# A change to a kernel

A Trainium2 kernel in raw Bass. Each change is traced through the code before it is run; then its result is given, and at the end why.

## The inputs

From the reference program:

~~~python
D_MODEL = 1024
BATCH = 1
SEQ = 512
DEPTH = 1
MIX_WIDTH = D_MODEL
GLA_HEADS = 4
GLA_DV = MIX_WIDTH // 2 // GLA_HEADS
GLA_DK = GLA_DV // 2
GLA_GATE_RANK = 16
GLA_GATE_NORM = 16.0
GLA_CHUNK = 64
SWA_HEAD_DIM = 64
SWA_Q_HEADS = MIX_WIDTH // 2 // SWA_HEAD_DIM
SWA_KV_HEADS = 2
SWA_BLOCK = 128
SWA_WINDOW = 128
REL_BUCKETS = 32
REL_MAX_DIST = 128
D_FF = 4 * D_MODEL
NORM_EPS = 1e-6
COL_SIZES = (
    GLA_HEADS * GLA_DK,
    GLA_HEADS * GLA_DK,
    GLA_HEADS * GLA_DV,
    GLA_HEADS * GLA_DV,
    2 * GLA_GATE_RANK,
    SWA_Q_HEADS * SWA_HEAD_DIM,
    SWA_KV_HEADS * SWA_HEAD_DIM,
    SWA_KV_HEADS * SWA_HEAD_DIM,
)
IN_COLS = int(sum(COL_SIZES))
SPLITS = [int(s) for s in np.cumsum(COL_SIZES)[:-1]]
DEPTH_2 = 2
HEAD_DIM = 64
Q_HEADS = 8
KV_HEADS = 2
GROUP = Q_HEADS // KV_HEADS
ATTN_WIDTH = Q_HEADS * HEAD_DIM
KV_WIDTH = KV_HEADS * HEAD_DIM
WINDOW = 128
BLOCK = 128
POOL_WIDTH = D_MODEL - ATTN_WIDTH
POOL_WINDOWS = (2, 4, 8, 16)
CONV_K = 31
def setup_inputs(seed=0):
    out = dict(first_inputs(seed))
    for name, value in second_inputs(seed + 1).items():
        if name != "x":
            out[name + "_2"] = value
    return out
def setup_inputs(seed=0):
    import zlib
    import numpy as np
    out = dict(_drawn_inputs(seed))
    spreads = {}
    factors = {'gla_norm': 2.888,
     'swa_sink': 64.0,
     'norm_mix_post': 2.937,
     'norm_mlp_pre': 10.244,
     'norm_mlp_post': 13.203,
     'a_sinks_2': 24.874,
     'c_dw_b_2': 15.511,
     'c_ln_b_2': 48.02,
     'pre_norm_2': 2.671,
     'post_norm_2': 11.351,
     'b_pool_scale_2': 3.141,
     'c_ln_g_2': 18.327}
    for name, (base, spread) in spreads.items():
        noise = np.random.default_rng([zlib.crc32(name.encode()), seed]).standard_normal(out[name].shape)
        drawn = base * np.exp(spread * noise) if base else spread * noise
        out[name] = __import__('jax').numpy.asarray(drawn.astype(out[name].dtype))
    for name, factor in factors.items():
        out[name] = (out[name] * factor).astype(out[name].dtype)
    return out
~~~

## The kernel

This version passes the check below. Parts that the changes do not touch are left out, as marked.

~~~python
import numpy as np
import concourse.bass as bass
from concourse import mybir
from contextlib import ExitStack
F32 = mybir.dt.float32
F32R = mybir.dt.float32r
I32 = mybir.dt.int32
ALU = mybir.AluOpType
ACT = mybir.ActivationFunctionType
AX = mybir.AxisListType
P = 128
TOK = 512
NBLK = TOK // P
D = 1024
KT = D // P
CW = 256
# ... lines 17 to 24 left out
STEPS = NBLK * 4
# ... lines 26 to 31 left out
PAIRED = 5
# ... lines 33 to 41 left out
TURN_AB = {0: 0, 1: 1, 3: 2, 4: 3}
# ... lines 43 to 45 left out
C_WIN, C_WOUT, C_UP0, C_DN0, C_UP1, C_DN1 = 0, 10, 14, 22, 30, 38
C_AIN, C_ABOUT, C_CAB, C_COUT, C_END = 46, 55, 59, 71, 75
E_WOUT, E_UP0, E_DN0, E_UP1, E_DN1 = 19, 27, 43, 51, 67
E_AIN, E_ABOUT, E_CAB, E_COUT = 75, 93, 101, 125
# ... lines 50 to 83 left out
MIX1_LOADS, MIX2_LOADS = 5, 4
# ... lines 85 to 96 left out
def block_kernel(nc, a, out):
    ctx = ExitStack()
    with ctx:
# ... lines 100 to 109 left out
        raw = sb("raw", [P, 2, KT, CW])
        w_hi = sb("w_hi", [P, 2, KT, CW], F32R)
        w_lo = sb("w_lo", [P, 2, KT, CW], F32R)
# ... lines 113 to 208 left out
        vacc = cA("vacc", [P, 2, TOK])
# ... lines 210 to 221 left out
        hi_done = sem("hi_done")
        lo_done = sem("lo_done")
# ... lines 224 to 240 left out
        mix1_in = sem("mix1_in")
# ... lines 242 to 257 left out
        sink_set = sem("sink_set")
# ... lines 259 to 263 left out
        pT_done = sem("pT_done")
# ... lines 265 to 303 left out
        mix2_in = sem("mix2_in")
# ... lines 305 to 315 left out
        prod_done = sem("prod_done")
# ... lines 317 to 319 left out
        conv_step = sem("conv_step")
# ... lines 321 to 337 left out
        def attention_unit(k, work):
            steps = [("qk", k)] if k < STEPS else []
            steps += [("transpose", k - 1)] if 1 <= k <= STEPS else []
            steps += [("softmax", k)] if k < STEPS else []
            steps += [("turn", (k - 2) // 4)] if k >= 5 and k % 4 == 1 else []
            return steps + work + ([("pv", k - 1)] if 1 <= k <= STEPS else [])
        def half_tiles(c):
            return [("tile", c, j, h) for j in range(2) for h in range(2)]
        def first_steps(c):
            return [("pair", c), ("evacuate", c, 0), ("evacuate", c, 1), ("split", c + 2),
                    ("evacuate", c + 1, 0), ("evacuate", c + 1, 1), ("split", c + 3),
                    ("tile", c + 2, 0), ("tile", c + 2, 1)]
        def mixer1_steps():
            steps = first_steps(0)
            steps += [("keys_values", 0), ("split", 4), ("tile", 3, 1)]
            k = 0
            for c in (4, 5, 6, 7, 8):
                for m, half in enumerate(half_tiles(c)[:2 if c == 8 else 4]):
# ... lines 356 to 362 left out
                    if 4 <= k <= 16:
                        if k >= 7 and k % 3 == 1:
                            work.append(("gla_keys", (k - 7) // 3))
                        if k <= 15:
                            work.append((("gla_gate", "gla_decay", "gla_scaled")[(k - 4) % 3], (k - 4) // 3))
# ... lines 368 to 376 left out
        def mixer2_steps():
            steps = first_steps(C_AIN)
            steps += [("keys_values", 1)]
            k = 0
            for c in (49, 50, 51, 52, 53):
                for m, half in enumerate(half_tiles(c)):
# ... lines 383 to 391 left out
                    steps += attention_unit(k, work) if k < STEPS + 2 else work
                    k += 1
            steps += [("attention_gate", 0)]
            steps += [("split", 55), ("tile", 54, 0), ("tile", 54, 1), ("pool_out", 0)]
# ... lines 396 to 399 left out
        LG, PT, SM, SINK, BIAS = (lg1, lg2), (pT1, pT2), (sm1, sm2), (sink1, sink2), (bias1, bias2)
        OQ = (oq1, oq2)
        QH, KH, KX, VT, VTOK, OO = (qs1, q2), (k1, k2), (k1x, k2x), (v1, v2), (v1_tok, v2_tok), (o1, o2)
        def o_tile(layer, hp):
            return (4 if layer == 0 else 0) + hp
# ... lines 405 to 407 left out
        def mixer_tile(c, j):
# ... lines 409 to 411 left out
            return E_AIN + 2 * (c - C_AIN) + j, 2 + j if c == C_AIN + 1 else j
        @block.sync
        def _(sp):
            def wait_slot(c):
                if isinstance(c, int) and c < 2:
                    return
                sp.wait_ge(lo_done, c - 1)
            def load(slot, w, n0, rows0=0, width=CW):
                rows = w[rows0:rows0 + D, :].rearrange("(k p) n -> p k n", p=P)
                for kk in (slice(0, KT // 2), slice(KT // 2, KT)):
                    sp.dma_start(raw[:, slot, kk, 0:width], rows[:, kk, bass.ds(n0, width)])\
# ... lines 423 to 436 left out
            for half in range(2):
                cu, cd = (C_UP0, C_DN0) if half == 0 else (C_UP1, C_DN1)
# ... lines 439 to 443 left out
            for i in range(9):
                wait_slot(C_AIN + i)
                load((C_AIN + i) % 2, a["a_w_in_2"][0], i * CW)
# ... lines 447 to 449 left out
            with sp.Fori(0, 2) as i:
                for s in range(TURN_CHUNKS):
                    slot = (C_CAB + s) % 2
                    wait_slot(i * TURN_CHUNKS + (C_CAB + s))
# ... lines 454 to 456 left out
                    for g in range(2):
                        sp.dma_start(raw[:, slot, :, g * P:(g + 1) * P],
                                     ab_cols[:, :, bass.ds(i * (TURN_TILES * P) + (g * D + TURN_AB[s] * P), P)])\
# ... lines 460 to 467 left out
        def _(pe):
# ... lines 469 to 472 left out
            def w_tiles(slot, k, j):
                return w_hi[:, slot, k, j * P:(j + 1) * P], w_lo[:, slot, k, j * P:(j + 1) * P]
# ... lines 475 to 478 left out
            def project_pair(c, e, n, order=range(KT), between={}):
                if e:
                    pe.wait_ge(evac_done, e)
                order = list(order)
                def part(i, k, s):
                    if i == 0:
                        pe.wait_ge(lo_done, c + s + 1)
                    if s == 0 or i >= PAIRED:
                        pe.wait_ge(act_lo_done, 8 * n + i + 1)
                    for j in range(2):
                        last = mm3(acc[:, 2 * s + j, :], *w_tiles((c + s) % 2, k, j),
                                   act_hi[:, k, :], act_lo[:, k, :], i == 0, i == KT - 1)
                        if i == KT - 1:
                            last.then_inc(tile_done[j], 1)
                for i in range(PAIRED):
                    if i in between:
                        between[i]()
                    for s in range(2):
                        part(i, order[i], s)
                for s in range(2):
                    if PAIRED + s in between:
                        between[PAIRED + s]()
                    for i in range(PAIRED, KT):
                        part(i, order[i], s)
            def project_chunks(c, e, order=range(KT)):
                for s in range(2):
                    pe.wait_ge(lo_done, c + (s + 1))
# ... lines 506 to 528 left out
            def token_sums(n):
                pe.wait_ge(sqsum_done, 7 * (n + 1))
                pe.matmul(ps7[:, :], ones[:, :], sq_sum[:, :], start=True, stop=False)
                pe.wait_ge(sq_done, 8 * (n + 1))
                pe.matmul(ps7[:, :], ones[:, :], sq[:, 1, :], start=False, stop=True).then_inc(rsum_done, 1)
            last_in_bank = {}
            def mixer_tile_pe(c, j, half=None):
# ... lines 536 to 543 left out
                if j == 0 or c == 3:
                    pe.wait_ge(lo_done, c + 1)
# ... lines 546 to 548 left out
                for k in ks:
                    if c == 3:
                        wh, wl = w_hi[:, 1, k, 0:P], w_lo[:, 1, k, 0:P]
# ... lines 552 to 577 left out
                pe.wait_ge(vtok_done, layer + 1)
                if turns:
                    pe.wait_ge(o_done, turns)
                if values:
                    pe.wait_ge(vatok_done, values)
                if gates:
                    pe.wait_ge(gx_done, gates)
            def mixer_step_pe(layer, step, at):
                what, i = step[0], step[1]
                if what == "tile":
                    mixer_tile_pe(*step[1:])
# ... lines 589 to 595 stand in the diff
                        pe.wait_ge(bias1_in, 2 * 16)
                        for h in range(8):
                            if h >= 2:
                                pe.wait_ge(bias1_done, h - 1)
                            pe.matmul(psT[:, h % 2, 0:BAND1], flip[:, :], hankel[:, h, :], start=True, stop=True)\
                              .then_inc(bias1_ps, 1)
                    pe.wait_ge(evac_done, 6 if layer == 0 else E_AIN + 6)
                    pe.wait_ge(r_done, 1 if layer == 0 else 5)
                    for b in range(NBLK):
                        last = pe.transpose(ps7[:, b * P:(b + 1) * P], VT[layer][:, b * P:(b + 1) * P], ident[:, :])
                    last.then_inc(vT_done, 1)
                elif what == "qk":
                    n, hp, k = i // 4, i % 4, 16 * layer + i
# ... lines 609 to 613 left out
                    for j in range(2):
                        keys = KH[layer] if hp // 2 == j else KX[layer]
                        h64 = slice(64 * j, 64 * j + 64)
                        last = pe.matmul(acc[:, 2 + j, 0:len(kbs) * P], QH[layer][h64, hp, n * P:(n + 1) * P],
                                         keys[h64, kbs[0] * P:(kbs[-1] + 1) * P], start=True, stop=True)
                    last.then_inc(qk_done, 1)
                elif what == "transpose":
# ... lines 621 to 625 left out
                    for b in range(len(kbs)):
                        for j in range(2):
                            last = pe.transpose(psTf[:, (2 * b + j) * P:(2 * b + j + 1) * P],
                                                LG[layer][:, i % 2, j, 1 + b * P:1 + (b + 1) * P], ident[:, :])
                    last.then_inc(pT_done, 1)
                elif what == "pv":
                    n, hp, k = i // 4, i % 4, 16 * layer + i
                    g = hp // 2
# ... lines 634 to 647 left out
                elif what == "turn":
                    pe.wait_ge(oq_done, 16 * layer + 4 * (i + 1))
                    ps7_free(layer, at)
                    for hp in range(4):
                        last = pe.transpose(ps7[:, hp * P:(hp + 1) * P], OQ[layer][:, hp, :], ident[:, :])
# ... lines 653 to 659 left out
                elif what == "gla_gate":
                    d, t = i % 2, i // 2
                    if i == 0:
                        pe.wait_ge(mix1_in, 16 * MIX1_LOADS)
# ... lines 664 to 673 left out
                elif what == "gla_dS":
                    pe.wait_ge(kst_done, 4)
                    pe.wait_ge(vatok_done, 4)
                    pe.wait_ge(pTs_done, STEPS)
                    pe.wait_ge(logits_done, STEPS)
# ... lines 679 to 726 left out
                elif what == "pool_out":
                    pe.wait_ge(mix2_in, 16 * MIX2_LOADS)
                    pe.wait_ge(o_done, 8)
                    pe.wait_ge(vtok_done, 2)
                    for g in range(4):
                        pe.wait_ge(pooled_done, g + 1)
                        dst = (ps6[:, :], ps7[:, :], psT[:, 0, :], psT[:, 1, :])[g]
                        pe.matmul(dst, pw[:, g, :], pooled[:, g, :], start=True, stop=True).then_inc(yb_ps, 1)
            for at, step in enumerate(STEPS_OF[0]):
                mixer_step_pe(0, step, at)
            order = (4, 5, 6, 7, 0, 1, 2, 3)
            c_par = 0
            pe.wait_ge(Am_done, 8)
# ... lines 740 to 746 stand in the diff
                        project_chunks(i * 2 + (C_UP0 + 2), i * 4 + (E_UP0 + 4))
                else:
                    with pe.Fori(0, 4) as i:
                        project_chunks(i * 2 + C_UP1, i * 4 + E_UP1)
                c0, e0 = (C_DN0, E_DN0) if half == 0 else (C_DN1, E_DN1)
                with pe.Fori(0, 2) as i:
                    for pair in range(2):
                        for kg in range(2):
                            pe.wait_ge(hlo_done, HID * half + 8 * (kg + 1))
                            pe.wait_ge(lo_done, i * 4 + (c0 + 2 * pair + kg + 1))
                            for j in range(2):
# ... lines 758 to 763 left out
                                last.then_inc(tile_done[j], 1)
            token_sums(3)
            for at, step in enumerate(STEPS_OF[1]):
                mixer_step_pe(1, step, at)
            c_par = C_ABOUT
            project_pair(C_ABOUT, E_ABOUT, 4)
            project_chunks(C_ABOUT + 2, E_ABOUT + 4)
            token_sums(5)
            c_par = C_CAB
            pe.wait_ge(taps_in, 16)
            for k in range(KT):
# ... lines 775 to 781 stand in the diff
                pe.wait_ge(conv_step, k + 2)
                last = pe.matmul(ps6[:, :], ones[:, :], conv[:, k, :], start=k == 0, stop=k == KT - 1)
            last.then_inc(musum_done, 1)
            for k in range(KT):
                pe.wait_ge(sq_done, 8 * 7 + k + 1)
                pe.matmul(ps7[:, :], ones[:, :], sq[:, k % 2, :], start=k == 0, stop=k == KT - 1)\
                  .then_inc(sqsum_done if k < KT - 1 else rsum_done, 1)
            project_pair(C_COUT, E_COUT, 6)
            project_chunks(C_COUT + 2, E_COUT + 4)
            token_sums(8)
            for f in range(2 * NBLK):
# ... lines 793 to 801 left out
        def _(pool):
# ... lines 803 to 805 left out
            chain.link(pool.memset(relw[32:33, :], -1e30))
            pool.memset(gate_w[:, :, :], 0.0).then_inc(gatew_set, 1)
            pool.wait_ge(gatew_set, 1)
            def sum_squares(n):
                for k in range(KT - 1):
                    pool.wait_ge(sq_done, 8 * n + k + 1)
                    if k == 0:
                        if n >= 1:
                            pool.wait_ge(rsum_done, n)
                        pool.tensor_copy(sq_sum[:, :], sq[:, k % 2, :]).then_inc(sqsum_done, 1)
                    else:
# ... lines 817 to 839 stand in the diff
                    if d == 0:
                        pool.wait_ge(enb_done, i + 1)
                        pool.tensor_tensor(kint(d, t), ka[:, t, :], gx[:, :], ALU.mult).then_inc(kint_done, 1)
                    pool.wait_ge(ek_done, i + 1)
                    pool.tensor_tensor(bb[:, :], ka[:, t, :], gl[:, :], ALU.mult).then_inc(ks_done, 1)
                    if d == 1:
                        pool.wait_ge(ks_done, i + 1)
                        pool.tensor_tensor(kint(d, t), ka[:, t, :], gx[:, :], ALU.mult).then_inc(kint_done, 1)
                elif what == "gla_dS" and i == 0:
                    pool.wait_ge(vtok_done, 1)
                    pool.wait_ge(pv_done, STEPS)
                    pool.memset(Am[:, :, :, :], 0.0).then_inc(Am_set, 1)
                elif what == "pool_window":
                    pool.wait_ge(evac_done, E_AIN + 2 * (5 + i // 2) + i % 2 + 1)
                    if i == 0:
                        pool.wait_ge(upad_set, 1)
                        pool.wait_ge(mix2_in, 16 * MIX2_LOADS)
                    else:
                        pool.wait_ge(pooled_done, i)
                    src = uu[:, i, :]
                    for m in range(i + 1):
                        sh, lo = 1 << m, (2 << m) - 1
                        dst = wsum[:, m % 2, :]
                        chain.link(pool.tensor_tensor(dst[:, lo:], src[:, lo:], src[:, lo - sh:UPAD + TOK - sh], ALU.add))
# ... lines 864 to 878 stand in the diff
            with pool.Fori(0, 2) as i:
                def gated(t):
                    pool.wait_ge(sig_done, i * TURN_TILES + (t + 1))
                    pool.wait_ge(conv_step, i * TURN_TILES + (max(t - 1, 0) + 1))
                    pool.tensor_tensor(glu[:, t % 2, CPAD:], ab[:, 0, :], ab[:, 1, :], ALU.mult).then_inc(glu_done, 1)
                for t in range(TURN_TILES):
# ... lines 885 to 891 stand in the diff
                        if m == 1:
                            pool.wait_ge(conv_step, i * TURN_TILES + (t + 1))
                            pool.tensor_tensor(pacc[:, :], prod[:, (g - 1) % 4, :], prod[:, g % 4, :], ALU.add)\
                                .then_inc(pacc_step, 1)
                        else:
                            pool.wait_ge(pacc_step, i * (TURN_TILES * ADDS) + (ADDS * (t + 1) + m - 1))
                            pool.tensor_tensor(pacc[:, :], pacc[:, :], prod[:, g % 4, :], ALU.add)\
                                .then_inc(pacc_step, 1)
            sum_squares(8)
            pool.wait_ge(r_done, 9)
            for k in range(1, KT, 2):
# ... lines 903 to 906 left out
        def _(act):
# ... lines 908 to 915 left out
            def split(c):
                slot = (c if isinstance(c, int) else c_par) % 2
                if isinstance(c, int):
                    act.wait_ge(raw_ready[slot], 32 * (c // 2 + 1))
                    if c >= 2:
                        act.wait_ge(tile_done[1], c - 1)
                else:
                    act.wait_ge(raw_ready[slot], c * 16 + 16 * (2 - slot))
                    act.wait_ge(tile_done[1], c - 1)
                if isinstance(c, int) and c == 3:
                    act.activation(w_hi[:, slot, :, 0:P], raw[:, slot, :, 0:P], ACT.Copy).then_inc(hi_done, 1)
                else:
                    act.activation(w_hi[:, slot, :, :], raw[:, slot, :, :], ACT.Copy).then_inc(hi_done, 1)
            def square(n, k, src):
                if k >= 2 or (k == 0 and n >= 1):
                    act.wait_ge(sqsum_done, 7 * n + max(k - 1, 0))
                elif n >= 1:
                    act.wait_ge(rsum_done, n)
                act.activation(sq[:, k % 2, :], src, ACT.Square).then_inc(sq_done, 1)
            def token_scale(n, src=None):
                act.wait_ge(rsum_done, n + 1)
                chain.link(act.activation(R[:, :], ps7[:, :], ACT.Ln, bias=eps[:, 0:1], scale=1.0 / D))
                act.activation(R[:, :], R[:, :], ACT.Exp, scale=-0.5).then_inc(r_done, 1)
            def boundary(n, gain):
                for k in range(KT):
                    act.wait_ge(resid_done, 8 * n + k + 1 if n else KT)
                    if n == 0 and k == 1:
                        split(1)
                    act.activation(act_hi[:, k, :], resid[:, k, :], ACT.Copy, scale=vec[:, gain + k:gain + k + 1])\
                       .then_inc(act_hi_done, 1)
                    square((0, 2, 4, 6)[n], k, resid[:, k, :])
            def halves(tensor, order, wait):
                for k in order:
                    wait(act, k)
                    act.activation(act_hi[:, k, :], tensor[:, k, :], ACT.Copy).then_inc(act_hi_done, 1)
            def mixer_step_act(layer, step):
                what, i = step[0], step[1]
                k = 16 * layer + i
                if what in ("split", "split_hi"):
                    split(i)
                elif what == "keys_values":
# ... lines 957 to 959 left out
                    act.wait_ge(evac_done, 6 if layer == 0 else E_AIN + 6)
# ... lines 961 to 965 left out
                elif what == "softmax":
                    w = len(window(layer, i // 4)[0]) * P + 1
                    act.wait_ge(negmax_done, k + 1)
                    for j in range(2):
                        row = LG[layer][:, i % 2, j, 0:w]
                        act.activation(row, row, ACT.Exp, bias=SM[layer][:, i % 2, j, 1:2],
                                       accum_out=SM[layer][:, i % 2, j, 2:3]).then_inc(exp_done, 1)
                elif what == "transpose":
                    w = len(window(layer, i // 4)[0]) * 2 * P
                    act.wait_ge(pT_done, k + 1)
# ... lines 976 to 1017 left out
                elif what == "attention_halves":
                    act.wait_ge(evac_done, E_WOUT)
                    halves(o1, (4, 5), lambda e, k: e.wait_ge(o_done, 4))
                    split(11)
                    halves(o1, (6, 7), lambda e, k: e.wait_ge(o_done, 4))
                elif what == "attention_gate":
                    act.wait_ge(evac_done, E_AIN + 10)
                    for h in range(4):
                        act.activation(ga2[:, h, :], ga2[:, h, :], ACT.Silu).then_inc(silu2_done, 1)
                elif what == "pool_out":
                    act.wait_ge(evac_done, E_ABOUT)
                    halves(o2, (0, 1), lambda e, k: e.wait_ge(ob_done, k + 1))
                    split(56)
                    halves(o2, (2, 3), lambda e, k: e.wait_ge(ob_done, k + 1))
                    for h in range(4):
                        act.activation(gb2[:, h, :], gb2[:, h, :], ACT.Silu).then_inc(silu2_done, 1)
                    exp_ln_tables()
                    halves(o2, (4, 5, 6, 7), lambda e, k: e.wait_ge(ob_done, k + 1))
            def head_scale(h):
                rr = (bb, eb)[h % 2]
                act.wait_ge(ogsum_done, h + 1)
                if h >= 2:
                    act.wait_ge(on_done, h - 1)
                chain.link(act.activation(rr[:, :], (ps6, ps7)[h % 2][:, :], ACT.Ln, bias=eps[:, 0:1], scale=1.0 / P))
                act.activation(rr[:, :], rr[:, :], ACT.Exp, scale=-0.5).then_inc(rr_done, 1)
            split(0)
            act.wait_ge(vec_ps, 1)
            act.activation(vec[:, :], ps7[:, 0:V_N], ACT.Copy).then_inc(vec_done, 1)
            act.wait_ge(vec_done, 1)
            boundary(0, V_PRE1)
            act.wait_ge(relf_ps, 1)
            act.activation(relF[:, :], ps6[0:8, :], ACT.Copy).then_inc(relf_sb, 1)
            act.wait_ge(relf_sb, 1)
            act.dma_start(relF_dram, relF[:, :]).then_inc(relf_out, 16)
            act.wait_ge(relf_out, 16)
            act.dma_start(hankel[:, :, :], bass.AP(relF_dram.tensor, 0, [[1, P], [512, 8], [1, BAND1]]))\
               .then_inc(bias1_in, 16)
            act.dma_start(flip[:, :], a["shapes"][:, 4 * P + TOK + 64:5 * P + TOK + 64]).then_inc(bias1_in, 16)
            act.dma_start(sink1[:, :], bass.AP(a["swa_sink"].tensor, 0, [[0, P], [1, 8]])).then_inc(mix1_in, 16)
            act.dma_start(masks[:, :, :], a["shapes"][:, 2 * P:4 * P].rearrange("p (d n) -> p d n", d=2))\
               .then_inc(mix1_in, 16)
            act.dma_start(restart[:, :], a["shapes"][:, 4 * P:4 * P + TOK]).then_inc(mix1_in, 16)
            act.wait_ge(gatew_set, 1)
            act.dma_start(gate_w[0:16, 0, :], a["w_gate_up_fwd"][0]).then_inc(mix1_in, 16)
            act.dma_start(gate_w[16:32, 1, :], a["w_gate_up_bwd"][0]).then_inc(mix1_in, 16)
# ... lines 1063 to 1071 left out
            def plain_turns(c0, turns, last=True):
                nonlocal c_par
                c_par = c0 + 1
                with act.Fori(0, turns) as i:
                    for s in range(2):
                        c_par = c0 + s + 1
                        split(i * 2 + (c0 + s + 1))
# ... lines 1079 to 1082 left out
            def out_squares(n, c, e):
                for k in range(KT):
                    if k in (0, 2, 4) and c + 2 + k // 2 < C_END:
                        split(c + 2 + k // 2)
                    act.wait_ge(evac_done, e + k + 1)
                    square(n, k, y[:, k, :])
                if c + 5 < C_END:
                    split(c + 5)
# ... lines 1091 to 1094 left out
            for half in range(2):
                cu, cd = (C_UP0, C_DN0) if half == 0 else (C_UP1, C_DN1)
                peeled = half == 0
                m0 = HID * half
                e_off = (E_UP0 if half == 0 else E_UP1 - HID)
# ... lines 1100 to 1108 left out
                if half == 0:
                    for s in range(2):
                        if s == 0:
                            split(cu + 2)
# ... lines 1113 to 1117 left out
                with act.Fori(0, 4 - first) as i:
                    for s in range(2):
                        c_par = cu + s + 1
                        split(i * 2 + (cu + 2 * first + s + 1))
# ... lines 1122 to 1126 left out
                else:
                    for p in range(4):
                        split(cd + 2 * p + 1)
                        split(cd + 2 * p + 2)
# ... lines 1131 to 1133 left out
                    split(C_AIN + 1)
            token_scale(3)
            act.dma_start(sink2[:, :], bass.AP(a["a_sinks_2"].tensor, 0, [[0, P], [1, 8]])).then_inc(mix2_in, 16)
            act.dma_start(bias2[:, :, :], a["alibi"]).then_inc(mix2_in, 16)
            act.dma_start(pw[:, :, :], a["b_pool_w_2"][0].rearrange("g c d -> c g d")).then_inc(mix2_in, 16)
            act.dma_start(wcnt[:, :, :], a["shapes"][:, 4 * P + TOK:4 * P + TOK + 64]
                          .rearrange("p (g n) -> p g n", g=4)).then_inc(mix2_in, 16)
# ... lines 1141 to 1143 left out
                mixer_step_act(1, step)
            out_squares(5, C_ABOUT, E_ABOUT)
            token_scale(5)
            act.dma_start(tap_rows[:, :], a["c_dw_w_2"][0, :, 0, :]).then_inc(taps_in, 16)
            act.wait_ge(taps_ps, 1)
            act.activation(taps[:, :, :], ps6[:, 0:KT * TAPS].rearrange("p (k t) -> p k t", k=KT), ACT.Copy)\
               .then_inc(taps_done, 1)
            boundary(3, V_PRE2B)
            token_scale(6)
            with act.Fori(0, 2) as i:
                for t in range(TURN_TILES):
# ... lines 1155 to 1164 stand in the diff
                            act.wait_ge(glu_done, i * TURN_TILES + (t + 2))
                            act.wait_ge(tapw_done, i * 2 + 2)
                        g = ACT_TAPS * t + m - 4
                        act.wait_ge(pacc_step, i * (TURN_TILES * ADDS)
                                    + (ADDS * (g // ACT_TAPS + 1) + max(1, g % ACT_TAPS)))
                        act.activation(prod[:, (g + 4) % 4, :], glu[:, t % 2, DVE_TAPS + m:DVE_TAPS + m + TOK],
                                       ACT.Copy, scale=tapw[:, t, DVE_TAPS + m:DVE_TAPS + m + 1])\
                           .then_inc(prod_done, 1)
            act.wait_ge(evac_done, E_COUT)
            act.activation(gate[:, :, :], gate[:, :, :], ACT.Silu).then_inc(gsilu_done, 1)
            exp_ln_tables()
# ... lines 1176 to 1197 left out
        def _(dve):
            chain = Chain(dve, dve_step)
            c_par = 0
            def split(c):
                slot = (c if isinstance(c, int) else c_par) % 2
                cols = slice(0, P) if isinstance(c, int) and c == 3 else slice(0, CW)
                dve.wait_ge(hi_done, c + 1)
                dve.tensor_tensor(w_lo[:, slot, :, cols], raw[:, slot, :, cols],
                                  w_hi[:, slot, :, cols].bitcast(F32), ALU.subtract).then_inc(lo_done, 1)
# ... lines 1207 to 1209 left out
            def lo_of_scaled(n, k, gain):
                dve.wait_ge(act_hi_done, 8 * (0, 2, 3, 5)[n] + k + 1)
                dve.scalar_tensor_tensor(out=act_lo[:, k, :], in0=resid[:, k, :],
                                         scalar=vec[:, gain + k:gain + k + 1],
                                         in1=act_hi[:, k, :].bitcast(F32), op0=ALU.mult, op1=ALU.subtract)\
# ... lines 1215 to 1231 left out
            def lower_halves(tensor, order, n, first):
                for m, k in enumerate(order):
                    dve.wait_ge(act_hi_done, 8 * n + first + m + 1)
                    dve.tensor_tensor(act_lo[:, k, :], tensor[:, k, :], act_hi[:, k, :].bitcast(F32), ALU.subtract)\
                       .then_inc(act_lo_done, 1)
            def mixer_tile_dve(c, j):
# ... lines 1238 to 1240 left out
                if c == C_AIN and j == 0:
# ... lines 1242 to 1259 left out
                else:
                    i, t = (c - C_AIN) // 2, 2 * ((c - C_AIN) % 2) + j
                    m = c - C_AIN
# ... lines 1263 to 1273 left out
            def mixer_step_dve(layer, step):
                what, i = step[0], step[1]
                k = 16 * layer + i
                if what in ("split", "split_lo"):
                    split(i)
                elif what in ("tile", "evacuate"):
                    if step[3:] != (0,):
                        mixer_tile_dve(step[1], step[2])
                elif what == "softmax":
                    n, hp = i // 4, i % 4
                    kbs, b0 = window(layer, n)
                    w = len(kbs) * P
# ... lines 1286 to 1296 stand in the diff
                    dve.wait_ge(logits_done, k + 1)
                    dve.wait_ge(sink_set, k + 1)
                    chain.link(dve.tensor_reduce(sm[:, :, 0], lg[:, :, 0:1 + w], AX.X, ALU.max))
                    dve.tensor_scalar(sm[:, :, 1], sm[:, :, 0], -1.0, None, ALU.mult).then_inc(negmax_done, 1)
                elif what == "pv":
                    dve.wait_ge(exp_done, 2 * (k + 1))
                    sm = SM[layer][:, i % 2, :, :]
                    chain.link(dve.reciprocal(sm[:, :, 3:4], sm[:, :, 2:3]))
                    dve.wait_ge(pv_done, k + 1)
                    if i % 4 == 0 and k >= 4:
                        dve.wait_ge(oT_done, k // 4)
# ... lines 1308 to 1317 left out
                elif what == "gla_decay":
# ... lines 1319 to 1321 left out
                    chain.link(dve.scalar_tensor_tensor(out=gx[:, :], in0=gx[:, :], scalar=0.0, in1=gl[:, :],
                                                        op0=ALU.min, op1=ALU.subtract))
                    if i == 0:
                        dve.wait_ge(mix1_in, 16 * MIX1_LOADS)
# ... lines 1326 to 1332 left out
                    dve.tensor_tensor(gl[:, :].rearrange("p (n c) -> p n c", c=GLA_C),
                                      b3[:, :, end:end + 1].to_broadcast([P, NCH, GLA_C]), b3, ALU.subtract)\
                       .then_inc(dk_done, 1)
                elif what == "gla_scaled":
# ... lines 1337 to 1375 left out
                elif what == "attention_halves":
                    lower_halves(o1, (4, 5), 1, 0)
                    split(11)
                    lower_halves(o1, (6, 7), 1, 2)
                elif what == "pooled":
                    dve.wait_ge(wsum_done, i + 1)
                    dve.scalar_tensor_tensor(out=pooled[:, i, :], in0=wsum[:, i % 2, UPAD:], scalar=1.0 / POOLW[i],
                                             in1=uu[:, i, UPAD:], op0=ALU.mult, op1=ALU.subtract)\
# ... lines 1384 to 1390 left out
                elif what == "pool_out":
                    lower_halves(o2, (0, 1), 4, 0)
                    split(56)
# ... lines 1394 to 1398 left out
                        dve.scalar_tensor_tensor(out=o2[:, 4 + g, :], in0=src, scalar=vec[:, V_PSC + g:V_PSC + g + 1],
                                                 in1=gb2[:, g, :], op0=ALU.mult, op1=ALU.mult).then_inc(ob_done, 1)
                        if g >= 1:
                            lower_halves(o2, (3 + g,), 4, 3 + g)
                    lower_halves(o2, (7,), 4, 7)
            def gla_normed(h):
                dve.wait_ge(rr_done, h + 1)
                dve.tensor_tensor(o1[:, h, :], o1[:, h, :], (bb, eb)[h % 2][:, :], ALU.mult).then_inc(on_done, 1)
            def out_tiles(c, e):
                for k in range(KT):
                    if k in (0, 2, 4) and c + 2 + k // 2 < C_END:
# ... lines 1410 to 1417 stand in the diff
                dve.wait_ge(xT_done, m + 1)
                dve.tensor_copy(resid[:, 4 * g:4 * g + 4, b * P:(b + 1) * P],
                                acc[:, m % 4, :].rearrange("p (k n) -> p k n", k=4)).then_inc(resid_done, 1)
            dve.wait_ge(vec_done, 1)
# ... lines 1422 to 1429 stand in the diff
            gla_normed(2)
            gla_normed(3)
            for h in range(4):
                dve.wait_ge(silu_done, h + 1)
                if h == 0:
                    dve.wait_ge(on_done, 4)
                dve.scalar_tensor_tensor(out=o1[:, h, :], in0=o1[:, h, :], scalar=vec[:, V_GN:V_GN + 1],
                                         in1=ga[:, h, :], op0=ALU.mult, op1=ALU.mult).then_inc(og_gated, 1)
                if h >= 1:
                    lower_halves(o1, (h - 1,), 1, 4 + h - 1)
            lower_halves(o1, (3,), 1, 7)
# ... lines 1441 to 1449 left out
            for half in range(2):
                cu, cd = (C_UP0, C_DN0) if half == 0 else (C_UP1, C_DN1)
                eu, ed = (E_UP0, E_DN0) if half == 0 else (E_UP1, E_DN1)
                first = 1 if half == 0 else 0
                if half == 0:
                    split(cu + 2)
                    for m in range(4):
                        up_tile(m % 2, m, cu + m // 2, eu + m, m, None, m - 1 if m >= 2 else None)
                        dve.wait_ge(hhi_done, m + 1)
                        dve.tensor_tensor(hid_lo[:, m, :], zq[:, m % 2, :], hid_hi[:, m, :].bitcast(F32), ALU.subtract)\
                           .then_inc(hlo_done, 1)
                with dve.Fori(0, 4 - first) as i:
                    for s in range(2):
                        c_par = cu + s + 1
                        split(i * 2 + (cu + 2 * first + s + 1))
                        for j in range(2):
# ... lines 1466 to 1469 left out
                            dve.tensor_tensor(hid_lo[:, bass.ds(mh, 1), :], zq[:, j:j + 1, :],
                                              hid_hi[:, bass.ds(mh, 1), :].bitcast(F32), ALU.subtract)\
                               .then_inc(hlo_done, 1)
                with dve.Fori(0, 2) as i:
                    for pair in range(2):
                        for kg in range(2):
                            c_par = cd + kg + 1
                            split(i * 4 + (cd + 2 * pair + kg + 1))
                        for j in range(2):
                            t = i * 4 + (2 * pair + j)
                            dve.wait_ge(tile_done[j], i * 4 + (cd + 2 * pair + 2))
                            yt = y[:, bass.ds(t, 1), :]
                            bank = acc[:, 2 * pair + j:2 * pair + j + 1, :]
                            if half == 0:
# ... lines 1484 to 1490 stand in the diff
            out_tiles(C_ABOUT, E_ABOUT)
# ... lines 1492 to 1499 stand in the diff
                    for j in range(2):
                        dve.wait_ge(tile_done[j], i * TURN_CHUNKS + (c + 1))
                        bank = acc[:, (2 * s + j) % 4:(2 * s + j) % 4 + 1, :]
                        R3 = R[:, :].rearrange("p (a n) -> p a n", a=1)
                        if s in TURN_AB:
                            if j == 0:
                                dve.wait_ge(glu_done, i * TURN_TILES + (TURN_AB[s] + 1))
                            dst = ab[:, j:j + 1, :]
                        else:
                            dst = gate[:, bass.ds(i * 4 + (2 * GATE_AT.index(s) + j), 1), :]
                        dve.tensor_tensor(dst, bank, R3, ALU.mult).then_inc(evac_done, 1)
                dve.wait_ge(prod_done, i * (TURN_TILES * ACT_TAPS) + 1)
                dve.tensor_copy(tapw[:, :, 0:TAPS], taps[:, bass.ds(i * TURN_TILES, TURN_TILES), :])\
                   .then_inc(tapw_done, 1)
                dve.tensor_copy(tapw[:, :, TAPS], vec[:, bass.ds(i * TURN_TILES + V_DWB, TURN_TILES)])\
                   .then_inc(tapw_done, 1)
                for t in range(TURN_TILES):
                    vsteps = DVE_TAPS + 1
                    for m in range(DVE_TAPS):
# ... lines 1519 to 1525 stand in the diff
                            dve.wait_ge(tapw_done, i * 2 + 2)
                            dve.wait_ge(glu_done, i * TURN_TILES + (t + 2))
                            dve.wait_ge(conv_step, i * TURN_TILES + (t + 1))
                        src, sums = glu[:, t % 2, m:m + TOK], vacc[:, m % 2, :]
                        if m >= 2:
                            dve.wait_ge(vacc_step, i * (TURN_TILES * vsteps) + (vsteps * t + m - 1))
                        if m == 0:
                            ins = dve.tensor_scalar(sums, src, tapw[:, t, 0:1], tapw[:, t, TAPS:TAPS + 1],
                                                    ALU.mult, ALU.add)
                        elif m == 1:
# ... lines 1536 to 1541 left out
                    dve.tensor_tensor(vacc[:, 0, :], vacc[:, 0, :], vacc[:, 1, :], ALU.add).then_inc(vacc_step, 1)
                    dve.wait_ge(vacc_step, i * (TURN_TILES * vsteps) + vsteps * (t + 1))
                    dve.wait_ge(pacc_step, i * (TURN_TILES * ADDS) + ADDS * (t + 2))
                    dve.tensor_tensor(conv[:, bass.ds(i * TURN_TILES + t, 1), :], vacc[:, 0:1, :],
                                      pacc[:, :].rearrange("p (a n) -> p a n", a=1), ALU.add).then_inc(conv_step, 1)
            dve.wait_ge(mu_done, 1)
            dve.wait_ge(conv_step, KT + 1)
            for k in range(KT):
                dve.tensor_tensor(conv[:, k, :], conv[:, k, :], mu[:, :], ALU.subtract).then_inc(cen_done, 1)
            dve.wait_ge(r_done, 8)
            dve.wait_ge(cen_done, KT)
            for k in range(KT + 2):
# ... lines 1554 to 1563 left out
                if k >= 2:
                    m = k - 2
                    dve.wait_ge(act_hi_done, 8 * 6 + m + 1)
                    dve.tensor_tensor(act_lo[:, m, :], yc[:, m % 2, :], act_hi[:, m, :].bitcast(F32), ALU.subtract)\
# ... lines 1568 to 1585 left out
    given.update(shapes=shape_constants(), onehot=t5_bucket_onehot(), alibi=alibi_band(),
                 vectors=vector_rows(given))
# ... lines 1588 to 1595 left out
~~~

## The check

Each version is built for the chip and then run in the instruction-level simulator with its race detector on. The run must end, and the outputs must be finite and agree with the reference within bounds. A version can fail by a data race, a semaphore race, a deadlock, NaN or inf, wrong values, a read of memory that it has not written, or a refusal by the build. The simulator fills memory that was never written with NaN and refuses most reads of bytes that still belong to an earlier tile. The race detector takes semaphore waits and drains, with what follows from them, as order. Queue order serves between TensorE's matmuls and transposes, except in the row-tile case below; on another engine it does not order a compute instruction's write after an earlier compute instruction's read, whatever the distance. It also counts as data races, when nothing orders them, two engines on one PSUM bank and 32-partition quadrant, reads included; two matmuls from different row tiles of one tiling mode into one bank and quadrant; and two Pool instructions in which different Q7 cores both read or both write the same 16 partitions, the cores being counted from each operand's start partition. A wait on an engine's compute instruction covers its earlier compute instructions. Most reads of SBUF or PSUM bytes last written under another tensor's name are refused, padding included.

## Change 1, to the kernel above

~~~diff
--- before.py
+++ after.py
@@ -589,7 +589,7 @@
                 elif what == "pair":
                     if layer == 0:
                         pe.wait_ge(resid_done, KT)
-                    project_pair(i, (0, E_AIN)[layer], (0, 3)[layer], between={PAIRED + 1: lambda: token_sums((0, 4)[layer])})
+                    project_pair(i, (0, E_AIN)[layer], (0, 3)[layer], between={PAIRED: lambda: token_sums((0, 4)[layer])})
                     last_in_bank.update({0: (0, E_AIN)[layer], 1: (0, E_AIN)[layer] + 1})
                 elif what == "keys_values":
                     if layer == 0:
@@ -740,7 +740,7 @@
             project_pair(C_WOUT, E_WOUT, 1, order, {1: lambda: gla_sum(3)})
             project_chunks(C_WOUT + 2, E_WOUT + 4, order)
             token_sums(1)
-            project_pair(C_UP0, E_UP0, 2, between={PAIRED + 1: lambda: token_sums(2)})
+            project_pair(C_UP0, E_UP0, 2, between={PAIRED: lambda: token_sums(2)})
             for half in range(2):
                 if half == 0:
                     with pe.Fori(0, 3) as i:
@@ -775,7 +775,7 @@
                 last = pe.transpose(ps6[:, k * TAPS:(k + 1) * TAPS], tap_rows[:, k * P:(k + 1) * P],
                                     ident[0:TAPS, 0:TAPS])
             last.then_inc(taps_ps, 1)
-            project_pair(C_CAB, E_CAB, 5, between={PAIRED + 1: lambda: token_sums(6)})
+            project_pair(C_CAB, E_CAB, 5, between={PAIRED: lambda: token_sums(6)})
             with pe.Fori(0, TURN_CHUNKS - 1) as i:
                 project_chunks(i * 2 + (C_CAB + 2), i * 4 + (E_CAB + 4))
             for k in range(KT):
@@ -817,23 +817,15 @@
                         pool.wait_ge(sqsum_done, 7 * n + k)
                         pool.tensor_tensor(sq_sum[:, :], sq_sum[:, :], sq[:, k % 2, :], ALU.add)\
                             .then_inc(sqsum_done, 1)
-            def sink_columns(layer, i):
-                k, hp = 16 * layer + i, i % 4
-                if i == 0:
-                    pool.wait_ge(*((mix1_in, 16 * MIX1_LOADS) if layer == 0 else (mix2_in, 16 * MIX2_LOADS)))
-                if i >= 2:
-                    pool.wait_ge(pT_done, k - 1)
-                pool.tensor_copy(LG[layer][:, i % 2, :, 0], SINK[layer][:, 2 * hp:2 * hp + 2]).then_inc(sink_set, 1)
+            def split(c):
+                pool.wait_ge(hi_done, c + 1)
+                pool.wait_ge(lo_done, c)
+                pool.tensor_tensor(w_lo[:, c % 2, :, :], raw[:, c % 2, :, :], w_hi[:, c % 2, :, :].bitcast(F32),
+                                   ALU.subtract).then_inc(lo_done, 1)
             def mixer_step_pool(layer, step):
                 what, i = step[0], step[1]
                 k = 16 * layer + i
-                if what == "keys_values":
-                    for m in range(2):
-                        sink_columns(layer, m)
-                elif what == "transpose":
-                    if i + 2 < STEPS:
-                        sink_columns(layer, i + 2)
-                elif what == "gla_scaled":
+                if what == "gla_scaled":
                     d, t = i % 2, i // 2
                     pool.wait_ge(evac_done, 11)
                     pool.wait_ge(eb_done, i + 1)
@@ -864,15 +856,21 @@
                         src = dst
                     pool.tensor_tensor(src[:, UPAD:UPAD + 16], src[:, UPAD:UPAD + 16], wcnt[:, i, :], ALU.mult)\
                         .then_inc(wsum_done, 1)
+            split(1)
             sum_squares(0)
             for step in STEPS_OF[0]:
                 mixer_step_pool(0, step)
-            for n in (1, 2, 3, 4):
-                sum_squares(n)
+            sum_squares(1)
+            split(C_UP0 + 1)
+            sum_squares(2)
+            sum_squares(3)
+            split(C_AIN + 1)
+            sum_squares(4)
             pool.memset(uu[:, :, 0:UPAD], 0.0).then_inc(upad_set, 1)
             for step in STEPS_OF[1]:
                 mixer_step_pool(1, step)
             sum_squares(5)
+            split(C_CAB + 1)
             pool.memset(glu[:, 0, 0:CPAD], 0.0).then_inc(glu_done, 1)
             pool.memset(glu[:, 1, 0:CPAD], 0.0).then_inc(pacc_step, ADDS)
             sum_squares(6)
@@ -885,7 +883,7 @@
                     work = [(x * ADDS // DVE_TAPS + 1, TURN_AB[s]) for x, s in TURN_WORK[t] if s in TURN_AB]
                     for m in range(1, ACT_TAPS):
                         for x, tile in work:
-                            if m == x:
+                            if m == (x + 3 if x > 1 else 1):
                                 gated(tile)
                         g = ACT_TAPS * t + m
                         pool.wait_ge(prod_done, i * (TURN_TILES * ACT_TAPS) + (g + 2))
@@ -1155,10 +1153,10 @@
                     work = [(x * ACT_TAPS // DVE_TAPS, s) for x, s in TURN_WORK[t]]
                     for m in range(ACT_TAPS):
                         for x, s in work:
-                            if m == x and s in TURN_AB:
+                            if m == (x + 3 if x else 0) and s in TURN_AB:
                                 act.wait_ge(evac_done, i * (2 * TURN_CHUNKS) + (E_CAB + 2 * s + 2))
                                 act.activation(ab[:, 1, :], ab[:, 1, :], ACT.Sigmoid).then_inc(sig_done, 1)
-                            if m == x + 2:
+                            if m == (x + 1 if x else 0):
                                 c_par = C_CAB + s + 2
                                 split(i * TURN_CHUNKS + (C_CAB + s + 2))
                         if m == 0:
@@ -1286,11 +1284,13 @@
                     lg, sm = LG[layer][:, i % 2, :, :], SM[layer][:, i % 2, :, :]
                     if i == 0 and layer == 0:
                         dve.wait_ge(bias1_done, 8)
+                        dve.wait_ge(mix1_in, 16 * MIX1_LOADS)
                     if i == 0 and layer == 1:
                         dve.wait_ge(mix2_in, 16 * MIX2_LOADS)
                     dve.wait_ge(qk_done, k + 1)
                     if i >= 2:
                         dve.wait_ge(pT_done, k - 1)
+                    dve.tensor_copy(lg[:, :, 0], SINK[layer][:, 2 * hp:2 * hp + 2]).then_inc(sink_set, 1)
                     dve.scalar_tensor_tensor(out=lg[:, :, 1:1 + w], in0=acc[:, 2:4, 0:w], scalar=QSCALE,
                                              in1=BIAS[layer][:, 2 * hp:2 * hp + 2, b0:b0 + w],
                                              op0=ALU.mult, op1=ALU.add).then_inc(logits_done, 1)
@@ -1410,8 +1410,6 @@
                         split(c + 2 + k // 2)
                     dve.wait_ge(tile_done[k % 2], c + k // 2 + 1)
                     dve.tensor_copy(y[:, k, :], acc[:, k % 4, :]).then_inc(evac_done, 1)
-                if c + 5 < C_END:
-                    split(c + 5)
             split(0)
             for m in range(2 * NBLK):
                 b, g = m // 2, m % 2
@@ -1422,8 +1420,6 @@
             dve.wait_ge(resid_done, KT)
             for k in range(KT - 1):
                 lo_of_scaled(0, k, V_PRE1)
-                if k == 1:
-                    split(1)
             lo_of_scaled(0, KT - 1, V_PRE1)
             for step in STEPS_OF[0]:
                 mixer_step_dve(0, step)
@@ -1484,7 +1480,6 @@
                                 dve.tensor_scalar(yt, bank, 1.0, None, ALU.mult).then_inc(evac_done, 1)
                             else:
                                 dve.tensor_tensor(yt, bank, yt, ALU.add).then_inc(evac_done, 1)
-            split(C_AIN + 1)
             boundary(2, V_POSTM, V_PRE2A, ty_e)
             for step in STEPS_OF[1]:
                 mixer_step_dve(1, step)
@@ -1492,8 +1487,8 @@
             boundary(3, V_POST2A, V_PRE2B, ty_c)
             dve.wait_ge(r_done, 7)
             dve.wait_ge(taps_done, 1)
-            dve.memset(vacc[:, 0, :], 0.0).then_inc(conv_step, 1)
-            dve.memset(vacc[:, 1, :], 0.0).then_inc(prod_done, 1)
+            dve.memset(vacc[:, 0, 0:1], 0.0).then_inc(conv_step, 1)
+            dve.memset(vacc[:, 1, 0:1], 0.0).then_inc(prod_done, 1)
             with dve.Fori(0, 2) as i:
                 def chunk_out(s):
                     c = C_CAB + s
@@ -1519,7 +1514,7 @@
                         for x, s in TURN_WORK[t]:
                             if m == x:
                                 chunk_out(s)
-                            if m == x + 5:
+                            if m == (x + 5 if x else 0):
                                 c_par = C_CAB + s + 2
                                 split(i * TURN_CHUNKS + (C_CAB + s + 2))
                         if m == 0:
~~~

### Trace

1. The hunks in order.
 - PE `pair` step, C_UP0 pair and C_CAB pair: `token_sums` moves from `PAIRED + 1` to `PAIRED` (ps7, rsum_done).
 - Pool: `sink_columns` goes; `split(c)` is new, called with 1, 15, 47, 60 (w_lo, raw, w_hi, hi_done, lo_done).
 - Pool loop: `gated` moves to `x + 3`, or stays at 1.
 - Act loop: sigmoid moves to `x + 3`, split to `x + 1`; both at 0 when x is 0.
 - DVE softmax: mix1_in wait, sink copy into `lg[:, :, 0]`, sink_set.
 - DVE: splits 15 and 60 (in `out_tiles`), 1 and 47 removed.
 - DVE: the vacc memsets shrink to one column.
 - DVE loop: split at m = 0 when x is 0.

2. Are the chunk counts kept? `out_tiles(C_WOUT=10)` lost c+5 = 15 and `out_tiles(C_ABOUT=55)` lost 60; C_COUT=71 gives 76, never below C_END=75. The explicit 1 and 47 also went. Pool gains exactly 1, C_UP0+1=15, C_AIN+1=47, C_CAB+1=60. Every lo_done increment still exists once, and chunk 3, the half-width one, is not among them.

3. lo_done now has two incrementing engines. Can DVE's next increment overtake Pool's? Pool's own comes after `pool.wait_ge(lo_done, c)`, so all DVE splits below c are in. DVE's split(c+1) waits hi_done c+2. Act's split(c+1) waits tile_done[1] >= c, so chunk c-1 must be finished on PE.
 For c=1: chunk 0 posts tile_done in `part(KT-1, ..., 0)`, and `part(0, order[0], 1)`, earlier on PE, waits lo_done 2. For 15, chunk 14 is the first of the C_UP0 pair and lo_done 16 is waited in part(0, s=1). For 47 and 60 the pairs start at 46 and 59, with the same shape. Each DVE increment therefore follows Pool's; no wait can be met by a different set.

4. Are the bytes safe in Pool's split? Reads of raw and w_hi follow hi_done c+1, which Act posts after raw_ready. Writing w_lo slot c%2 needs PE finished with chunk c-2: Act's wait tile_done[1] >= c-1 covers that (14 for c=15, 46 for 47, 59 for 60). The earlier DVE write of the slot is covered by lo_done >= c. Reloading raw for c+2 waits lo_done c+1, and rewriting w_hi waits chunk c, which waited Pool's increment. All operands start at partition 0 in SBUF, a `tensor_tensor` that Pool may run; no PSUM is touched. The PE reads of w_lo wait lo_done as before.

5. Can Pool's place in its queue block anything?
 - split(1): Act reaches split(1) at boundary k=1. Its first square that waits on Pool is k=2 (`sqsum_done >= 1`). Pool needs only hi_done 2 and lo_done 1. No cycle.
 - split(15): Act's comes after its squares for n=1, whose sums Pool has already made; lo_done 15 comes from DVE's split(14) at k=4. sum_squares(2) follows, and the PE pair waits for both.
 - split(47): after sum_squares(3). Act's split(47) stands just before `token_scale(3)`; it needs chunk 45 finished. Of Pool, PE's `token_sums(3)` needs only sums made earlier.
 - split(60): Act's follows the squares in `out_squares(5, ...)`; DVE's split(59) is at k=4.
 No cycle in any of them.

6. Did a removed DVE split order something else on DVE? It supplied a wait on hi_done. What follows 15, 47 and 60 is a boundary whose interior is left out. The printed chain of token_scale through r_done would cover Act's reads of y if the boundary waits there, but that line is not shown. After split(1), each `lo_of_scaled` waits its own act_hi_done.

7. Does the earlier `token_sums` wait on something behind it? It waits sqsum_done and sq_done, fed by Act's boundary and Pool; these wait, among others, on resid_done, earlier rsum_done and on each other, not on the pair's tile_done. ps7's earlier reader is Act's Ln or the vec copy, before the squares in Act's queue, so sqsum_done, which Pool posts behind its own sq_done waits, covers it. It stays its own bank. This closes.

8. Sink copy. Who else touches column 0? The reduce of step k-2 and Act's in-place Exp. DVE's copy follows `pT_done >= k-1`, the same wait that guards the logits written next into columns 1 on. For i < 2 it follows qk_done, as the logits do. The reduce waits `sink_set >= k+1`, so the same-engine read is ordered; k=0 needs 1, k=31 needs 32, and 32 copies are made. Sinks: `mix1_in` 80 at layer 0, mix2_in at layer 1. The five mix1 loads wait gatew_set, which Pool posts before split(1). Shapes are [P,2] both sides.

9. Did Pool's lost `pT_done` waits guard another Pool write? `bb` is rewritten by `gla_scaled` in units 6, 9, 12, 15, and `gla_keys` in 7, 10, 13, 16 presumably reads it on PE. Formerly unit 9's sink wait, pT_done 9, covered unit 7. Now Pool waits eb_done and ek_done. Their producing lines are left out; if they are Act exponentials in unit 8 or 9, they come after Act's own `act.wait_ge(pT_done, k + 1)` of transpose 7 or 8, issued after PE's unit 7 work. Covered on that reading. Pool's mix2_in is still waited in `pool_window`; `Am` waits pv_done STEPS.

10. Convolution loop. For x = 0, DVE does chunk_out(s), then split(s+2) at m=0. Act at m=0 does the sigmoid (needs that evac), then split(s+2) (needs chunk s). DVE waits hi_done only after its evac; Act waits nothing later. With t=0, s=0: evac, sig_done, `gated(0)` at Pool m=1 before any prod wait, then glu_done 2 for DVE. No cycle.
 For x > 0, Act splits before its sigmoid. That split needs chunk s on PE, hence the split of chunk s, two work items earlier or ahead of the loop. Pool blocks in `gated` at x_p+3, where x_p = x*ADDS//DVE_TAPS+1 is at least x_a; Act before its sigmoid at x_a+3 issued taps to x_a+2, which need pool adds only to x_a-2. Pool has those. No cycle.
 Could x+3 pass the last m and drop a sigmoid or gate? TURN_WORK and the tap counts are left out; DVE's x+5 is reached, so x is at most DVE_TAPS-6, and with similar tap counts x_a+3 fits. It stays a residual risk.

11. vacc one-column memsets: does a read meet unwritten columns? m=0 writes all of vacc[:,0] by `tensor_scalar`. Line 1536 is left out, but on t ≥ 1 slot 1 holds the former sum and nothing zeroes it, so m=1 must overwrite it. The increments stay. The writes after the memsets follow the prod_done 1 and conv_step 1 waits.

12. Weighing: no certain fault appears. The riskiest new access is Pool's write of w_lo and shared lo_done, closed by `pool.wait_ge(lo_done, c)` and Act's tile_done wait. What is left is the unseen work table, where a dropped gate would hang, and the hidden producers of ek_done. The forecast is a pass.

Verdict before the run: it passes the check (chance of passing: 83 in 100).

### Result

The version passed the check.

## Why change 1 passed

A near version failed with a semaphore race:

~~~text
SemaphoreRace: Pool (I-4281) increments semaphore 103:lo_done from 1 to 2 and is not ordered after SP (I-146)'s wait for it >= 1, which can be met by DVE (I-6317) (incremented it to 1) and also by this update: on hardware the wait may pass after either.
~~~

From that version to this one:

~~~diff
--- before.py
+++ after.py
@@ -820,4 +820,5 @@
             def split(c):
                 pool.wait_ge(hi_done, c + 1)
+                pool.wait_ge(lo_done, c)
                 pool.tensor_tensor(w_lo[:, c % 2, :, :], raw[:, c % 2, :, :], w_hi[:, c % 2, :, :].bitcast(F32),
                                    ALU.subtract).then_inc(lo_done, 1)
@@ -937,4 +938,6 @@
                 for k in range(KT):
                     act.wait_ge(resid_done, 8 * n + k + 1 if n else KT)
+                    if n == 0 and k == 1:
+                        split(1)
                     act.activation(act_hi[:, k, :], resid[:, k, :], ACT.Copy, scale=vec[:, gain + k:gain + k + 1])\
                        .then_inc(act_hi_done, 1)
@@ -1037,5 +1040,4 @@
                 act.activation(rr[:, :], rr[:, :], ACT.Exp, scale=-0.5).then_inc(rr_done, 1)
             split(0)
-            split(1)
             act.wait_ge(vec_ps, 1)
             act.activation(vec[:, :], ps7[:, 0:V_N], ACT.Copy).then_inc(vec_done, 1)
~~~

The change could most easily have broken in `lo_done`, which DVE alone incremented in the printed lines and which Pool now increments too. In Pool's `split(c)`, `pool.wait_ge(lo_done, c)` holds the increment to c + 1 until the c earlier ones are in.

The near version lacked that wait, and Act ran `split(1)` right after `split(0)`. Pool then waited only for `hi_done` 2, which did not wait for DVE's `split(0)`. The message says so: DVE's update could make the count 1, but so could Pool's, and SP's wait for `lo_done >= 1`, likely `wait_slot(2)`, could pass after either. After Pool's alone, SP could reload slot 0 while DVE still read it. The deciding rule is the message's: an increment that the wait does not count, but that can also meet it, must be ordered after the wait, or after the increments that the wait counts.

The passing version also moves Act's `split(1)` behind `resid_done` at `KT`. DVE posts that after its own `split(0)`, so this orders chunk 1 as well. Either edit alone: not run. The new wait covers all four Pool calls.

DVE cannot run ahead of Pool either: its split c + 1 needs Act's, hence `tile_done[1] >= c`, and PE waits for Pool's increment before finishing chunk c - 1.

On a chip. No chip run of this version is shown, and a pass in the simulator leaves that open.

The trace in hindsight. The forecast was right, and for the right cause: step 3 decided it through `pool.wait_ge(lo_done, c)`, and in the other direction through `tile_done`.

Step 8 is false in "The five mix1 loads wait gatew_set": only the two `gate_w` loads follow `act.wait_ge(gatew_set, 1)`; `sink1`, `masks` and `restart` are issued before it. The wait for 16 * 5 = 80 still covers all five.

Steps 6, 9, 10 and 11 rested on left-out lines: the boundary's waits, the `ek_done` producers, `TURN_WORK` with the tap counts, and the second tap. The pass settles these doubts for the simulator only.

To carry over. When a second engine takes over some increments of a counting semaphore, check in both directions that each increment is ordered after the other engine's earlier ones, or after every wait that does not count it, so that no wait can be met by the wrong one.
